# A change to a kernel

A Trainium2 kernel in raw Bass. Each change is traced through the code before it is run; then its result is given, and at the end why.

## The inputs

From the reference program:

~~~python
D_MODEL = 1024
BATCH = 1
SEQ = 512
DEPTH = 2
GRID_W = 64
CTX_LEN = 256
D_FF = 4 * D_MODEL
CONV_K = 4
CONV_LEFT = 2
GDN_HEADS = 4
GDN_DK = 128
GDN_DV = 128
GDN_W = GDN_HEADS * GDN_DK
GDN_CHUNK = 64
LRU_W = D_MODEL - GDN_HEADS * GDN_DV
LRU_BLOCKS = 8
LRU_BW = LRU_W // LRU_BLOCKS
LRU_C = 8.0
EV_IN = 4 * GDN_W + 4 * GDN_HEADS + 2 * LRU_W
DIFF_HEADS = 8
DIFF_D = D_MODEL // DIFF_HEADS // 2
DIFF_DV = 2 * DIFF_D
Q_BLOCK = 128
ROPE_THETA = 10000.0
N_EVEN = (DEPTH + 1) // 2
N_ODD = DEPTH // 2
DEEPNORM_ALPHA = (2 * DEPTH) ** 0.25
DEEPNORM_BETA = (8 * DEPTH) ** -0.25
NORM_EPS = 1e-6
kernel_name = 'hybrid_gdn_rglru_diffattn_prefix_trunk'
F32 = jnp.float32
~~~

The reference program's inputs, by name, type and shape:

~~~text
x: float32 [1, 512, 1024]
c: float32 [1, 1024]
ctx: float32 [1, 256, 1024]
c_ctx: float32 [1024]
ada_w: float32 [2, 1024, 6144]
ada_b: float32 [2, 6144]
ln_g: float32 [2, 2, 1024]
ln_b: float32 [2, 2, 1024]
mlp_w1: float32 [2, 1024, 4096]
mlp_w2: float32 [2, 4096, 1024]
mix_w_out: float32 [2, 1024, 1024]
ev_w_in: float32 [1, 1024, 3088]
ev_qkv_conv: float32 [1, 4, 1536]
ev_a_log: float32 [1, 2, 4]
ev_dt_bias: float32 [1, 2, 4]
ev_gdn_norm: float32 [1, 128]
ev_lru_conv_w: float32 [1, 4, 512]
ev_lru_conv_b: float32 [1, 512]
ev_lru_gate_w: float32 [1, 2, 2, 8, 64, 64]
ev_lru_gate_b: float32 [1, 2, 2, 512]
ev_lru_lambda: float32 [1, 2, 512]
od_w_qkv: float32 [1, 1024, 3072]
od_lambda: float32 [1, 4, 64]
od_subln: float32 [1, 128]
~~~

## The kernel

This version passes the check below. Parts that the changes do not touch are left out, as marked.

~~~python
import math
from contextlib import ExitStack
import numpy as np
import concourse.bass as bass
from concourse import mybir
F32 = mybir.dt.float32
F32R = mybir.dt.float32r
ACT = mybir.ActivationFunctionType
ALU = mybir.AluOpType
AX = mybir.AxisListType
P = 128
D = 1024
KD = D // P
CTX, LAT = 256, 512
TOK = CTX + LAT
NT = TOK // P
DFF = 4 * D
HEADS = 4
GAP = 2
CW = TOK + GAP
LO = CTX + GAP
EPS = 1e-6
ALPHA = 4 ** 0.25
LAM_INIT = 0.8 - 0.6 * math.exp(-0.3)
QC, KC, VC, ZC, AC, XC, GC = 0, 512, 1024, 1536, 2048, 2064, 2576
GELU0 = math.sqrt(2 / math.pi)
GELU1 = GELU0 * 0.044715
LEVELS = 6
BWD_TILE = [1, 0, 5, 4, 3, 2]
PIECES = [(0, CTX, 0), (CTX, TOK, 1)]
# ... lines 31 to 59 left out
CG_CUM, CG_LAST, CG_ROW, CG_INCL, CG_LEV = 0, 2, 4, 8, 10
NG = 10 + 2 * LEVELS
def trunk(nc, I, out, dbg=None):
    with ExitStack() as ctx:
        def at(name, kb, shape, dt=F32):
            return nc.alloc_sbuf_tensor_at(name, shape, dt, offset=int(kb * 1024))
        def sems(names):
            return [ctx.enter_context(nc.semaphore(n)) for n in names.split()]
        ident = at("ident", 2, [P, P])
# ... lines 69 to 71 left out
        ada = at("ada", 3.75, [P, 96, 2])
        convw = at("convw", 4.5, [P, 48])
        sil = at("sil", 4.75, [P, 2, KD])
# ... lines 75 to 78 left out
        onesD = at("onesD", 5.25, [P, P])
        eps2 = at("eps2", 5.8125, [P, 2])
        hT = at("hT", 6, [P, KD, TOK])
        raw = at("raw", 30, [P, 2, KD, 256])
        whi = at("whi", 46, [P, 2, KD, P], F32R)
        wlo = at("wlo", 54, [P, 2, KD, P], F32R)
        uhi = at("uhi", 62, [P, KD, TOK], F32R)
        ulo = at("ulo", 86, [P, KD, TOK], F32R)
        uf = at("uf", 110, [P, 2, TOK])
        xtok = at("xtok", 116, [P, NT, D])
        aw = at("aw", 140, [P, 2, KD, 512])
        arow = at("arow", 172, [2, 2, 512])
        rowsA = at("rowsA", 177, [P, P])
        rowsB = at("rowsB", 177.5, [P, P])
        rowsC = at("rowsC", 178, [P, P])
        adab = at("adab", 178.5, [P, 96])
        zT = at("zT", 116, [P, 4, TOK])
        gT = at("gT", 128, [P, 4, TOK])
        xrT = at("xrT", 140, [P, 4, CW])
        qtok = at("qtok", 152.5, [P, NT, HEADS, P])
        ktok = at("ktok", 164.5, [P, NT, HEADS, P])
        vtok = at("vtok", 176.5, [P, NT, HEADS, P])
        cbuf = at("cbuf", 188.5, [P, 2, CW + 3])
        ybuf = at("ybuf", 194.75, [P, 2, CW])
        tbuf = at("tbuf", 201, [P, 2, CW])
# ... lines 104 to 134 left out
        S = at("S", 140, [P, 8, P])
# ... lines 136 to 164 left out
        lrow = at("lrow", 195.5, [P, 2 * P])
        otok = at("otok", 116, [P, 4, D])
        G = ctx.enter_context(nc.psum_tensor("G", [P, 4, 512], F32))
        X = ctx.enter_context(nc.psum_tensor("X", [P, 4, 512], F32))
        Gf = G[:].rearrange("p a b -> p (a b)")
        Xf = X[:].rearrange("p a b -> p (a b)")
        (const_in, ones_ready, rows_in, cols_in, x_in, sil_t, sil_ready, rows_mm, prm_ready, tr_x, h0_ready) = sems(
            "const_in ones_ready rows_in cols_in x_in sil_t sil_ready rows_mm prm_ready tr_x h0_ready")
        ada_in = sems("ada_in0 ada_in1")
        (ada_mm, ada_row, ada_col, ada_ready) = sems("ada_mm ada_row ada_col ada_ready")
        (uf_ready, uhi_ready, ulo_ready) = sems("uf_ready uhi_ready ulo_ready")
        raw_in = sems("raw_in0 raw_in1")
        (w_hi, w_lo, mm_done, evac_done, res_done) = sems("w_hi w_lo mm_done evac_done res_done")
        (pad_zero, conv_step, tanh_done, silu_done, tr_done, tok_done, z_tanh, z_done, g_sq, g_in, g_tanh, g_done) = sems(
            "pad_zero conv_step tanh_done silu_done tr_done tok_done z_tanh z_done g_sq g_in g_tanh g_done")
        (wab_in, wab_hi, wab_lo, ab_mm, ab_ready, bc_in) = sems("wab_in wab_hi wab_lo ab_mm ab_ready bc_in")
        (dve_chain, act_chain, act_small, dve_small, cum_mm, gates_mm, gates_ready, gate_tanh, lru_at, lru_w, lru_sqrt, lru_y,
         gw_zero, gw_in) = sems(
            "dve_chain act_chain act_small dve_small cum_mm gates_mm gates_ready gate_tanh lru_at lru_w lru_sqrt lru_y gw_zero gw_in")
# ... lines 184 to 200 left out
        U_OUT0, U_MLP0, U_QKV, U_OUT1, U_MLP1, U_END = 24, 32, 96, 120, 128, 192
        R_OUT0, R_MLP0, R_OUT1, R_MLP1 = 0, 8, 40, 48
        E_QKV = 24
        EV_COLS = [c + 256 * t for c, n in ((QC, 6), (XC, 2), (ZC, 2), (GC, 2)) for t in range(n)]
        def pair_source(n):
            def view(w, r0, c0):
                return w[r0:r0 + D, c0:c0 + 256].rearrange("(k p) n -> p k n", p=P)
            u = 2 * n
            if u < U_OUT0:
                return view(I["ev_w_in"][0], 0, EV_COLS[n])
            if u < U_MLP0:
                return view(I["mix_w_out"][0], 0, 256 * (n - U_OUT0 // 2))
            if U_QKV <= u < U_OUT1:
                j = n - U_QKV // 2
                return view(I["od_w_qkv"][0], 0, (D + 256 * j) if j < 8 else 256 * (j - 8))
            if U_OUT1 <= u < U_MLP1:
                return view(I["mix_w_out"][1], 0, 256 * (n - U_OUT1 // 2))
            layer, m = (0, n - U_MLP0 // 2) if u < U_QKV else (1, n - U_MLP1 // 2)
            quarter, j = m // 8, m % 8
            if j < 4:
                return view(I["mlp_w1"][layer], 0, D * quarter + 256 * j)
            return view(I["mlp_w2"][layer], D * quarter, 256 * (j - 4))
        block = ctx.enter_context(nc.Block())
        def small(o, n):
            return sm[:, o:o + n]
        abS = small(0, 96).rearrange("p (t w d h) -> p t w d h", t=6, w=2, d=2)
        spx = small(96, 56)
        spa, spz, sps, spp, spm = (small(152 + 56 * q, 56) for q in range(5))
        gS = small(432, 48)
        bS = small(480, 48)
        gamS = small(528, 48)
        glS = small(576, 48)
# ... lines 233 to 241 left out
        def m3(ap, a):
            return ap.rearrange("p (t r) -> p t r", t=a)
        def bc_cols(ap4):
            return ap4.unsqueeze(2).to_broadcast([P, 4, P])
        def bc_mask(ap):
            return ap.unsqueeze(1).to_broadcast([P, 4, P])
        ADA_LAT, ADA_CTX = 0, 1
        def adacol(layer, q, k, who):
            return ada[:, layer * 48 + q * 8 + k, who:who + 1]
        def half_of(d, s):
            return s if d == 0 else 1 - s
        def tile_of(d, p):
            return p if d == 0 else BWD_TILE[p]
        @block.sync
        def _(sp):
            sp.dma_start(ident[:], I["c_eye"]).then_inc(const_in, 16)
            sp.dma_start(cols[:, 0], I["c"][0].rearrange("(p j) -> p j", p=P)).then_inc(cols_in, 16)
            sp.dma_start(cols[:, 1], I["c_ctx"].rearrange("(p j) -> p j", p=P)).then_inc(cols_in, 16)
            def load_ada(n):
                if n >= 2:
                    sp.wait_ge(ada_mm, n - 1)
                sp.dma_start(aw[:, n % 2], I["ada_w"][n // 12].rearrange("(p j) n -> p j n", p=P)[
                    :, :, (n % 12) * 512:(n % 12 + 1) * 512]).then_inc(ada_in[n % 2], 16)
            load_ada(0)
            sp.dma_start(xtok[:, 0:2], I["ctx"][0].rearrange("(t p) d -> p t d", p=P)).then_inc(x_in, 16)
            sp.dma_start(xtok[:, 2:6], I["x"][0].rearrange("(t p) d -> p t d", p=P)).then_inc(x_in, 16)
            load_ada(1)
            sp.dma_start(rowsA[0:32], I["ln_g"].rearrange("l j (k p) -> (l j k) p", p=P)).then_inc(rows_in, 16)
            sp.dma_start(rowsA[32:64], I["ln_b"].rearrange("l j (k p) -> (l j k) p", p=P)).then_inc(rows_in, 16)
            sp.dma_start(rowsA[64:112], I["ev_qkv_conv"].rearrange("a t (k p) -> (a t k) p", p=P)).then_inc(rows_in, 16)
            sp.dma_start(rowsB[0:16], I["ev_lru_conv_w"].rearrange("a t (k p) -> (a t k) p", p=P)).then_inc(rows_in, 16)
            sp.dma_start(rowsB[16:20], I["ev_lru_conv_b"].rearrange("a (k p) -> (a k) p", p=P)).then_inc(rows_in, 16)
            sp.dma_start(rowsB[20:36], I["ev_lru_gate_b"].rearrange("a d g (k p) -> (a d g k) p", p=P)).then_inc(rows_in, 16)
            sp.dma_start(rowsB[36:44], I["ev_lru_lambda"].rearrange("a d (k p) -> (a d k) p", p=P)).then_inc(rows_in, 16)
            sp.dma_start(rowsB[44:45], I["ev_gdn_norm"]).then_inc(rows_in, 16)
            sp.dma_start(rowsB[45:46], I["od_subln"]).then_inc(rows_in, 16)
            sp.dma_start(rowsC[0:96], I["ada_b"].rearrange("l (k p) -> (l k) p", p=P)).then_inc(rows_in, 16)
            for n in range(2, 24):
                load_ada(n)
            sp.wait_ge(ulo_ready, 8)
            sp.dma_start(wab[:], I["ev_w_in"][0][:, AC:AC + 16].rearrange("(k p) n -> p k n", p=P)).then_inc(wab_in, 16)
            sp.dma_start(albc, I["ev_a_log"].rearrange("a d h -> a (d h)").to_broadcast([P, 8])).then_inc(bc_in, 16)
            sp.dma_start(dtbc, I["ev_dt_bias"].rearrange("a d h -> a (d h)").to_broadcast([P, 8])).then_inc(bc_in, 16)
            def load_pair(n):
                if n >= 2:
                    sp.wait_ge(w_lo, 2 * (n - 1))
                sp.dma_start(raw[:, n % 2], pair_source(n)).then_inc(raw_in[n % 2], 16)
            for n in range(U_OUT0 // 2):
                load_pair(n)
            sp.wait_ge(gw_zero, 1)
            for e in range(2):
                for d in range(2):
                    for g in range(2):
                        sp.dma_start(gw[64 * e:64 * e + 64, (2 * d + g) * 4:(2 * d + g) * 4 + 4, 64 * e:64 * e + 64],
                                     I["ev_lru_gate_w"][0, d, g].rearrange("(c e) i j -> e i c j", e=2)[e]).then_inc(gw_in, 16)
            sp.wait_ge(w_lo, U_OUT0)
            sp.dma_start(gc[:], I["c_gdn"]).then_inc(gc_in, 16)
            sp.wait_ge(o_y, 4)
            for n in range(U_OUT0 // 2, U_QKV // 2 + 2):
                load_pair(n)
            sp.wait_ge(ln_h, 16)
            sp.dma_start(rc[:], I["c_rope"]).then_inc(rope_in, 16)
            sp.dma_start(lrow[:], I["od_lambda"].rearrange("a r d -> a (r d)").to_broadcast([P, 256])).then_inc(lam_in, 16)
            for n in range(U_QKV // 2 + 2, U_END // 2):
                load_pair(n)
            for t in range(4):
                sp.wait_ge(fin_ready, 2 * (t + 1))
                sp.dma_start(out[0, t * P:(t + 1) * P, :], otok[:, t]).then_inc(out_done, 16)
            sp.wait_ge(out_done, 64)
        @block.gpsimd
        def _(pool):
            nc.gpsimd.memset(ones[:], 1.0).then_inc(ones_ready, 1)
            nc.gpsimd.memset(eps2[:], EPS / ALPHA ** 2).then_inc(ones_ready, 1)
            nc.gpsimd.memset(onesD[:], 1.0 / D).then_inc(ones_ready, 1)
            pool.wait_ge(ada_ready, 6)
            pool.wait_ge(ulo_ready, 8)
            nc.gpsimd.memset(cbuf[:], 0.0).then_inc(pad_zero, 1)
            pool.wait_ge(tok_done, 12)
            pool.wait_ge(conv_step, 64)
            nc.gpsimd.memset(gw[:], 0.0).then_inc(gw_zero, 1)
            pool.wait_ge(lru_y, 8)
            nc.gpsimd.memset(vn[0][:], 0.0).then_inc(state_zero, 1)
            nc.gpsimd.memset(vn[1][:], 0.0).then_inc(state_zero, 1)
            nc.gpsimd.memset(S[:], 0.0).then_inc(state_zero, 1)
            pool.wait_ge(gc_in, 16)
            for p in range(6):
                for d in range(2):
                    n = 2 * p + d
                    t = tile_of(d, p)
                    pool.wait_ge(gd_exp, n + 1)
                    pool.wait_ge(qkT_ready, 12)
                    nc.gpsimd.tensor_tensor(qd[d][p % 2][:], qd[d][p % 2][:], qT[:, :, t * P:(t + 1) * P],
                                            ALU.mult).then_inc(gd_qd, 1)
                for lev in range(LEVELS):
                    for d in range(2):
                        n = 2 * p + d
                        pool.wait_ge(gd_at, n + 1)
                        if lev >= 2 or p > 0:
                            pool.wait_ge(lv_p, 2 * (LEVELS * p + lev - 2) + d + 1)
                        if lev == 2:
                            pool.wait_ge(lv_xt, 2 * LEVELS * p + d + 1)
                        nc.gpsimd.tensor_tensor(ot[d][lev % 2][:], att[d][:], bc_mask(gc[:, CG_LEV + 2 * lev + d]),
                                                ALU.mult).then_inc(lv_ot, 1)
                for d in range(2):
                    n = 2 * p + d
                    t = tile_of(d, p)
                    r = slice(4 * d, 4 * d + 4)
                    pool.wait_ge(gd_brow, n + 1)
                    nc.gpsimd.tensor_tensor(dg[d][:], ktok[:, t], bc_cols(m3(bES, 6)[:, p, r]), ALU.mult).then_inc(bk_ready, 1)
                    if p > 0:
                        pool.wait_ge(ch_o, 2 * p)
                    nc.gpsimd.tensor_tensor(kd[d][:], ktok[:, t], bc_cols(m3(glS, 6)[:, p, r]), ALU.mult).then_inc(kd_ready, 1)
                    nc.gpsimd.tensor_tensor(bv[d][:], vtok[:, t], bc_cols(m3(bS, 6)[:, p, r]), ALU.mult).then_inc(bv_ready, 1)
        @block.scalar
        def _(act):
            chain = [0]
            def link(ins):
                chain[0] += 1
                ins.then_inc(act_chain, 1)
                act.wait_ge(act_chain, chain[0])
            def split_hi(par, unit):
                act.wait_ge(raw_in[(par // 2) % 2], 16 * (unit // 4 + 1))
                if unit >= 2:
                    act.wait_ge(mm_done, unit - 1)
                nc.scalar.activation(whi[:, par % 2], raw[:, (par // 2) % 2, :, (par % 2) * P:(par % 2 + 1) * P],
                                     ACT.Copy).then_inc(w_hi, 1)
            def slot(par, piece):
                start, stop, bank = piece
                return G[:, 2 * (par % 2) + bank, 0:stop - start]
            act.wait_ge(cols_in, 32)
            nc.scalar.activation(silt[:], cols[:], ACT.Tanh, scale=0.5).then_inc(sil_t, 1)
            for k in range(KD):
                act.wait_ge(tr_x, k + 1)
                for pc_ in PIECES:
                    last = nc.scalar.activation(hT[:, k, pc_[0]:pc_[1]], slot(k, pc_), ACT.Copy)
                last.then_inc(h0_ready, 1)
            for n in range(24):
                act.wait_ge(ada_mm, n + 1)
                if n >= 2:
                    act.wait_ge(ada_col, n - 1)
                nc.scalar.activation(arow[:, n % 2], X[0:2, n % 2, :], ACT.Copy).then_inc(ada_row, 1)
            def round_u(m, k, span, units):
                act.wait_ge(uf_ready, 8 * m + k + 1)
                if units:
                    act.wait_ge(mm_done, units)
                nc.scalar.activation(uhi[:, k, span[0]:span[1]], uf[:, k % 2, span[0]:span[1]], ACT.Copy).then_inc(uhi_ready, 1)
            for k in range(KD):
                round_u(0, k, (0, TOK), 0)
            act.wait_ge(wab_in, 16)
            nc.scalar.activation(wabhi[:], wab[:], ACT.Copy).then_inc(wab_hi, 1)
            split_hi(0, 0)
            act.wait_ge(pad_zero, 1)
            for u in range(U_OUT0 + 2):
                if u + 1 < U_OUT0:
                    split_hi((u + 1) % 4, u + 1)
                if 1 <= u <= 12:
                    act.wait_ge(conv_step, 4 * u)
                    if u >= 3:
                        act.wait_ge(silu_done, u - 2)
                    nc.scalar.activation(tbuf[:, (u - 1) % 2], ybuf[:, (u - 1) % 2], ACT.Tanh).then_inc(tanh_done, 1)
                if 2 <= u <= 13:
                    act.wait_ge(tr_done, u - 1)
                    dst = (qtok, ktok, vtok)[(u - 2) // 4]
                    nc.scalar.activation(dst[:, :, (u - 2) % 4, :], Xf[:, 0:TOK].rearrange("p (t c) -> p t c", t=NT),
                                         ACT.Copy).then_inc(tok_done, 1)
                if u >= U_OUT0:
                    continue
                act.wait_ge(mm_done, u + 1)
                if u < 16:
                    if u >= 2:
                        act.wait_ge(conv_step, 4 * (u - 1))
                    nc.scalar.activation(cbuf[:, u % 2, 2:2 + CTX], slot(u, PIECES[0]), ACT.Copy)
                    nc.scalar.activation(cbuf[:, u % 2, 4 + CTX:4 + TOK], slot(u, PIECES[1]), ACT.Copy).then_inc(evac_done, 1)
                else:
                    dst = zT if u < 20 else gT
                    for pc_ in PIECES:
                        last = nc.scalar.activation(dst[:, u % 4, pc_[0]:pc_[1]], slot(u, pc_), ACT.Copy, scale=0.5)
# ... lines 419 to 483 left out
            for t in range(NT):
                for w, dst in ((0, qT), (1, kT)):
                    act.wait_ge(qkT_mm, 2 * t + w + 1)
                    nc.scalar.activation(dst[:, :, t * P:(t + 1) * P], X[:, w, :].rearrange("p (h c) -> p h c", h=4),
                                         ACT.Copy).then_inc(qkT_ready, 1)
            def chain_act(p, s):
                c = 2 * p + s
                act.wait_ge(ch_v, 2 * c + 1)
                act.wait_ge(state_zero, 3)
                if c >= 2:
                    act.wait_ge(ch_o, c - 1)
                h = 64 * half_of(0, s)
                nc.scalar.activation(vn[s][h:h + 64, 0:4], X[h:h + 64, 0, :].rearrange("p (r c) -> p r c", r=4),
                                     ACT.Copy).then_inc(ch_vnf, 1)
            for p in range(7):
                if p < 6:
# ... lines 500 to 510 left out
                for lev in range(LEVELS):
                    if p < 6 and lev > 0:
                        for d in range(2):
# ... lines 514 to 516 left out
                            nc.scalar.activation(pm[d][:], G[:, 2 * d, :].rearrange("p (r c) -> p r c", r=4),
                                                 ACT.Copy).then_inc(lv_pm, 1)
                    if p >= 1 and lev in (1, 3):
                        chain_act(p - 1, lev // 2)
# ... lines 521 to 556 left out
            def mlp(layer, q, span, u0, h0, last_quarter):
                base = u0 + 16 * q
                def split(j):
                    pair_uses = (u0 // 4 + 4 * q) + (j // 4) + 1
                    act.wait_ge(raw_in[(j // 2) % 2], 16 * pair_uses)
                    act.wait_ge(mm_done, base + (j - 1))
                    nc.scalar.activation(whi[:, j % 2], raw[:, (j // 2) % 2, :, (j % 2) * P:(j % 2 + 1) * P],
                                         ACT.Copy).then_inc(w_hi, 1)
                def round_h(j):
                    act.wait_ge(hh_done, h0 + 8 * q + (j + 3))
                    act.wait_ge(mm_done, base)
                    nc.scalar.activation(h1hi[:, j, span[0]:span[1]], hh[:, j % 2, span[0]:span[1]],
                                         ACT.Copy).then_inc(h1hi_done, 1)
                for j in range(8):
                    split(j + 1)
# ... lines 572 to 591 left out
            for u in range(U_QKV, U_OUT1):
# ... lines 593 to 595 left out
                if 9 <= j <= 16:
                    act.wait_ge(vtr_mm, j - 8)
                    nc.scalar.activation(v1[:, :, (j - 9) * P:(j - 8) * P], Xf[:, 1024:1024 + TOK].rearrange("p (t c) -> p t c", t=NT),
                                         ACT.Copy).then_inc(v_ready, 1)
                act.wait_ge(mm_done, u + 1)
                if j < 8:
                    if j >= 2:
                        act.wait_ge(kq_ready, j - 1)
                    nc.scalar.activation(k1[:, j, 0:CTX], slot(u, PIECES[0]), ACT.Copy)
                    nc.scalar.activation(kb[:, j % 2, CTX:TOK], slot(u, PIECES[1]), ACT.Copy).then_inc(evac_done, 1)
                elif j < 16:
                    act.wait_ge(kq_ready, min(8, j - 1))
                    if j >= 10:
                        act.wait_ge(vtr_mm, j - 9)
                    nc.scalar.activation(kb[:, j % 2, 0:CTX], slot(u, PIECES[0]), ACT.Copy)
                    nc.scalar.activation(kb[:, j % 2, CTX:TOK], slot(u, PIECES[1]), ACT.Copy).then_inc(evac_done, 1)
                else:
                    act.wait_ge(vtr_mm, min(8, j - 9))
                    if j >= 18:
                        act.wait_ge(kq_ready, j - 9)
                    nc.scalar.activation(kb[:, j % 2, CTX:TOK], slot(u, PIECES[1]), ACT.Copy, scale=0.125).then_inc(evac_done, 1)
            act.wait_ge(lam_ready, 1)
            nc.scalar.activation(nlam[:, 2:4], nlam[:, 0:2], ACT.Exp).then_inc(lam_ready, 1)
            for it in range(33):
# ... lines 620 to 626 left out
                if it >= 1:
                    i = it - 1
                    act.wait_ge(pt_mm, i + 1)
                    if i >= 2:
                        act.wait_ge(pv_mm, i - 1)
                    nc.scalar.activation(pT[:, i % 2], Xf[:, 0:TOK], ACT.Copy).then_inc(pt_ready, 1)
            for qt in range(4):
                act.wait_ge(o_ready, 32)
# ... lines 635 to 639 left out
            for k in range(KD):
                act.wait_ge(ot_mm, k + 1)
                nc.scalar.activation(y1[:, k], X[:, k % 2, :], ACT.Copy, scale=subg[:, 0:1]).then_inc(y1_ready, 1)
            act.wait_ge(y1_ready, 8)
            act.wait_ge(ot_mm, 8)
            for k in range(KD):
                nc.scalar.activation(uhi[:, k, CTX:TOK], y1[:, k], ACT.Copy).then_inc(uhi_ready, 1)
            for j in range(8):
                split_hi((j + 1) % 4, U_OUT1 + j + 1)
# ... lines 649 to 655 left out
            for t in range(4):
                for w in range(2):
                    act.wait_ge(fin_mm, 2 * t + w + 1)
                    nc.scalar.activation(otok[:, t, 512 * w:512 * w + 512], G[:, w, :], ACT.Copy).then_inc(fin_ready, 1)
        @block.vector
        def _(dve):
            V = nc.vector
            chain = [0]
            def link(ins):
                chain[0] += 1
                ins.then_inc(dve_chain, 1)
                dve.wait_ge(dve_chain, chain[0])
            def split_lo(par, unit):
                dve.wait_ge(w_hi, unit + 1)
                V.tensor_tensor(wlo[:, par % 2], raw[:, (par // 2) % 2, :, (par % 2) * P:(par % 2 + 1) * P],
                                whi[:, par % 2].bitcast(F32), ALU.subtract).then_inc(w_lo, 1)
            def modulate(ubase, layer, qs, span, ready, n_ready):
                def full(k):
                    dve.wait_ge(ready, n_ready + k + 1)
                    if ubase or k >= 2:
                        dve.wait_ge(ulo_ready, ubase + max(0, k - 1))
                    for s, e, bank in PIECES:
                        if s >= span[0]:
                            who = ADA_CTX if bank == 0 else ADA_LAT
                            last = V.tensor_scalar(uf[:, k % 2, s:e], hT[:, k, s:e], adacol(layer, qs + 1, k, who),
                                                   adacol(layer, qs, k, who), ALU.mult, ALU.add)
                    last.then_inc(uf_ready, 1)
                full(0)
                for k in range(KD):
                    if k + 1 < KD:
                        full(k + 1)
                    dve.wait_ge(uhi_ready, ubase + k + 1)
                    a, b = span
                    V.tensor_tensor(ulo[:, k, a:b], uf[:, k % 2, a:b], uhi[:, k, a:b].bitcast(F32),
                                    ALU.subtract).then_inc(ulo_ready, 1)
            dve.sem_inc(hh_done, 2)
            dve.sem_inc(h1lo_done, 2)
            dve.wait_ge(sil_t, 1)
            link(V.scalar_tensor_tensor(sil[:], silt[:], 1.0, cols[:], ALU.add, ALU.mult))
            V.tensor_scalar(sil[:], sil[:], 0.5, None, ALU.mult).then_inc(sil_ready, 1)
            dve.wait_ge(rows_mm, 3)
            V.tensor_scalar(prmA[:], X[:, 2, 0:112], 1.0, None, ALU.mult)
            V.tensor_scalar(prmB[:], X[:, 2, 112:158], 1.0, None, ALU.mult)
            V.tensor_scalar(adab[:], X[:, 2, 160:256], 1.0, None, ALU.mult).then_inc(prm_ready, 1)
            dve.wait_ge(prm_ready, 1)
            V.tensor_scalar(convw[:], prmA[:, 64:112], 0.5, None, ALU.mult)
            link(V.tensor_scalar(subg[:, 0:1], prmB[:, 45:46], 1.0 - LAM_INIT, None, ALU.mult))
            for layer in range(2):
                dve.wait_ge(ada_col, 12 * (layer + 1))
                cs = ada[:, 48 * layer:48 * layer + 48]
                V.tensor_tensor(cs, X[:, 2 + layer, 256 if layer == 0 else 0:(256 if layer == 0 else 0) + 96].rearrange("p (k w) -> p k w", w=2),
                                adab[:, 48 * layer:48 * layer + 48].unsqueeze(2).to_broadcast([P, 48, 2]), ALU.add).then_inc(ada_ready, 1)
                dve.wait_ge(ada_ready, 3 * layer + 1)
                cq = cs.rearrange("p (a q k) w -> p a q (k w)", a=2, q=3)
                V.tensor_scalar(cq[:, :, 1], cq[:, :, 1], 1.0, None, ALU.add).then_inc(ada_ready, 1)
                V.tensor_scalar(cq[:, :, 2], cq[:, :, 2], 1.0 / ALPHA, None, ALU.mult).then_inc(ada_ready, 1)
            dve.wait_ge(ada_ready, 6)
            modulate(0, 0, 0, (0, TOK), h0_ready, 0)
            dve.wait_ge(wab_hi, 1)
            V.tensor_tensor(wablo[:], wab[:], wabhi[:].bitcast(F32), ALU.subtract).then_inc(wab_lo, 1)
            split_lo(0, 0)
            for u in range(U_OUT0 + 1):
                if u + 1 < U_OUT0:
                    split_lo((u + 1) % 4, u + 1)
                if 1 <= u <= 12:
                    dve.wait_ge(tanh_done, u)
                    V.scalar_tensor_tensor(ybuf[:, (u - 1) % 2], tbuf[:, (u - 1) % 2], 1.0, ybuf[:, (u - 1) % 2],
                                           ALU.add, ALU.mult).then_inc(silu_done, 1)
                if u < 16:
                    dve.wait_ge(evac_done, u + 1)
                    if 2 <= u < 12:
                        dve.wait_ge(tr_done, u - 1)
                    y = ybuf[:, u % 2] if u < 12 else xrT[:, u - 12]
                    for tap in range(4):
# ... lines 730 to 819 left out
            def v4(ap):
                return ap.rearrange("p (r c) -> p r c", r=4)
# ... lines 822 to 918 left out
            def residual(unit, par, f, layer, qg, span, rbase):
                dve.wait_ge(mm_done, unit + 1)
                for s, e, bank in PIECES:
                    if s >= span[0]:
                        who = ADA_CTX if bank == 0 else ADA_LAT
                        last = V.scalar_tensor_tensor(hT[:, f, s:e], G[:, 2 * (par % 2) + bank, 0:e - s],
                                                      adacol(layer, qg, f, who), hT[:, f, s:e], ALU.mult, ALU.add)
                last.then_inc(res_done, 1)
            def layer_norm(c, span, rbase):
# ... lines 928 to 938 left out
                for k in range(KD):
                    V.tensor_tensor(hT[:, k, a:b], hT[:, k, a:b], lrs[:, a:b], ALU.mult).then_inc(ln_xn, 1)
            def mlp(layer, q, span, u0, h0, rbase, last_quarter):
                base = u0 + 16 * q
                a, b = span
                def split(j):
                    dve.wait_ge(w_hi, base + (j + 1))
                    V.tensor_tensor(wlo[:, j % 2], raw[:, (j // 2) % 2, :, (j % 2) * P:(j % 2 + 1) * P],
                                    whi[:, j % 2].bitcast(F32), ALU.subtract).then_inc(w_lo, 1)
                def low_h(j):
                    dve.wait_ge(h1hi_done, h0 + 8 * q + (j + 1))
                    V.tensor_tensor(h1lo[:, j, a:b], hh[:, j % 2, a:b], h1hi[:, j, a:b].bitcast(F32),
                                    ALU.subtract).then_inc(h1lo_done, 1)
                for j in range(8):
                    split(j + 1)
# ... lines 954 to 1004 left out
            for it in range(34):
                def maximum(m):
                    dve.wait_ge(sc_mm, 2 * it + m + 1)
                    if it >= 2:
                        dve.wait_ge(ex_ready, 2 * (it - 2) + m + 1)
                    V.tensor_reduce(nmx[:, it % 2, m:m + 1], Gf[:, 1024 * m:1024 * m + TOK], AX.X, ALU.max,
                                    negate=True).then_inc(mx_ready, 1)
                if it < 32:
                    maximum(0)
# ... lines 1014 to 1037 left out
            for qt in range(4):
                v = oo[:, qt].rearrange("p (h c) -> p h c", h=8)
                V.tensor_tensor(v, v, ors[:, 1, 8 * qt:8 * qt + 8].unsqueeze(2).to_broadcast([P, 8, P]), ALU.mult).then_inc(on_ready, 1)
            for k in range(KD):
                dve.wait_ge(uhi_ready, 32 + k + 1)
                V.tensor_tensor(ulo[:, k, CTX:TOK], y1[:, k], uhi[:, k, CTX:TOK].bitcast(F32), ALU.subtract).then_inc(ulo_ready, 1)
            for j in range(8):
                split_lo((j + 1) % 4, U_OUT1 + j + 1)
                residual(U_OUT1 + j, j, j, 1, 2, (CTX, TOK), R_OUT1)
            layer_norm(2, (CTX, TOK), R_OUT1)
            modulate(40, 1, 3, (CTX, TOK), ln_h, 16)
            with dve.Fori(0, 3) as q:
                mlp(1, q, (CTX, TOK), U_MLP1, 32, R_MLP1, False)
            mlp(1, 3, (CTX, TOK), U_MLP1, 32, R_MLP1, True)
            layer_norm(3, (CTX, TOK), R_MLP1 + 24)
        @block.tensor
        def _(pe):
            mm = nc.tensor.matmul
            tr = nc.tensor.transpose
            def gemm(par, w_ready, src_hi, src_lo, span, k_waits=None):
                pe.wait_ge(w_lo, w_ready)
                pieces = [x for x in PIECES if x[0] >= span[0]]
                for k in range(KD):
                    if k_waits is not None:
                        pe.wait_ge(k_waits[0], k_waits[1] + k)
                    for w, x, first, final in ((whi, src_hi, True, False), (whi, src_lo, False, False), (wlo, src_hi, False, True)):
                        for s, e, bank in pieces:
                            last = mm(G[:, 2 * (par % 2) + bank, 0:e - s], w[:, par % 2, k], x[:, k, s:e],
                                      start=(k == 0 and first), stop=(k == KD - 1 and final))
                last.then_inc(mm_done, 1)
            pe.wait_ge(const_in, 16)
            pe.wait_ge(ones_ready, 3)
            pe.wait_ge(x_in, 32)
            for k in range(KD):
                if k >= 2:
                    pe.wait_ge(h0_ready, k - 1)
                for t in range(NT):
                    bank, col = (0, t * P) if t < 2 else (1, (t - 2) * P)
                    last = tr(G[:, 2 * (k % 2) + bank, col:col + P], xtok[:, t, k * P:(k + 1) * P], ident[:])
                last.then_inc(tr_x, 1)
            pe.wait_ge(rows_in, 160)
            tr(X[:, 2, 0:112], rowsA[0:112], ident[0:112, 0:112]).then_inc(rows_mm, 1)
            tr(X[:, 2, 112:158], rowsB[0:46], ident[0:46, 0:46]).then_inc(rows_mm, 1)
            tr(X[:, 2, 160:256], rowsC[0:96], ident[0:96, 0:96]).then_inc(rows_mm, 1)
            pe.wait_ge(prm_ready, 1)
            pe.wait_ge(sil_ready, 1)
            for n in range(25):
                if n < 24:
                    pe.wait_ge(ada_in[n % 2], 16 * (n // 2 + 1))
                    if n >= 2:
                        pe.wait_ge(ada_row, n - 1)
                    for k in range(KD):
                        last = mm(X[0:2, n % 2, :], sil[:, :, k], aw[:, n % 2, k], start=(k == 0), stop=(k == KD - 1))
                    last.then_inc(ada_mm, 1)
                if n >= 1:
                    pe.wait_ge(ada_row, n)
                    for w in range(4):
                        i = (n - 1) * 4 + w
                        o = (256 if i < 48 else 0) + 2 * (i % 48)
                        last = mm(X[:, 2 + i // 48, o:o + 2], arow[:, (n - 1) % 2, w * P:(w + 1) * P], ident[0:2, 0:2],
                                  start=True, stop=True)
                    last.then_inc(ada_col, 1)
            def gates_ab():
                pe.wait_ge(wab_lo, 1)
                for t in range(NT):
                    for k in range(KD):
                        for w, x, a, b in ((wabhi, uhi, True, False), (wabhi, ulo, False, False), (wablo, uhi, False, True)):
                            last = mm(X[:, 2, 16 * t:16 * t + 16], x[:, k, t * P:(t + 1) * P], w[:, k],
                                      start=(k == 0 and a), stop=(k == KD - 1 and b))
                last.then_inc(ab_mm, 1)
            pe.wait_ge(ada_ready, 6)
            for u in range(U_OUT0):
                if u >= 2:
                    pe.wait_ge(evac_done, u - 1)
                gemm(u, u + 1, uhi, ulo, (0, TOK), (ulo_ready, 1) if u == 0 else None)
                if 2 <= u <= 13:
                    pe.wait_ge(silu_done, u - 1)
                    if u >= 3:
                        pe.wait_ge(tok_done, u - 2)
                    for t in range(NT):
                        o = t * P if t < 2 else LO + (t - 2) * P
                        last = tr(Xf[:, t * P:(t + 1) * P], ybuf[:, (u - 2) % 2, o:o + P], ident[:])
                    last.then_inc(tr_done, 1)
            gates_ab()
# ... lines 1122 to 1162 left out
            def four(bank, lhs, rhs, sem):
                for r in range(4):
                    last = mm(G[:, bank, r * P:(r + 1) * P], lhs(r), rhs(r), start=True, stop=True)
                last.then_inc(sem, 1)
# ... lines 1167 to 1210 left out
            for p in range(7):
                if p < 6:
                    for d in range(2):
# ... lines 1214 to 1217 left out
                        else:
                            pe.wait_ge(lv_xt, 2 * (LEVELS * p - 1) + d + 1)
                        mm(G[:, 2 * d, :], ones[:], dg[d][:], start=True, stop=True).then_inc(gd_row, 1)
                    if p == 0:
                        pe.wait_ge(qkT_ready, 12)
# ... lines 1223 to 1228 left out
                    for d in range(2):
                        pe.wait_ge(gd_diag, 4 * p + 2 + d + 1)
                        pe.wait_ge(gd_diff, 2 * p + d + 1)
                        mm(G[:, 2 * d, :], ones[:], dg[d][:], start=True, stop=True).then_inc(gd_brow, 1)
                    for d in range(2):
                        t = tile_of(d, p)
# ... lines 1235 to 1280 left out
            def layer_norm(c, span, rbase):
                pieces = [x for x in PIECES if x[0] >= span[0]]
                for k in range(KD):
                    pe.wait_ge(res_done, rbase + k + 1)
                    for s, e, bank in pieces:
                        last = mm(X[:, bank, 0:e - s], onesD[:], hT[:, k, s:e], start=(k == 0), stop=(k == KD - 1))
                last.then_inc(ln_mean, 1)
                for k in range(KD):
                    pe.wait_ge(ln_sq, 8 * c + k + 1)
                    for s, e, bank in pieces:
                        last = mm(X[:, 2 + bank, 0:e - s], onesD[:], lsq[:, k % 2, s:e], start=(k == 0), stop=(k == KD - 1))
                    last.then_inc(ln_var, 1)
# ... lines 1293 to 1388 left out
_INS = ["x", "c", "ctx", "c_ctx", "ada_w", "ada_b", "ln_g", "ln_b", "mlp_w1", "mlp_w2", "mix_w_out", "ev_w_in",
        "ev_qkv_conv", "ev_a_log", "ev_dt_bias", "ev_gdn_norm", "ev_lru_conv_w", "ev_lru_conv_b", "ev_lru_gate_w",
        "ev_lru_gate_b", "ev_lru_lambda", "od_w_qkv", "od_lambda", "od_subln"]
def kernel(**inputs):
# ... lines 1393 to 1399 left out
    args = {n: nc.dram_tensor(f"in_{n}_dram", a.shape, mybir.dt.from_np(a.dtype), kind="ExternalInput").ap()
            for n, a in arrays.items()}
    out = nc.dram_tensor("out_0_dram", (1, LAT, D), F32, kind="ExternalOutput").ap()
# ... lines 1403 to 1406 left out
~~~

## The check

Each version is built for the chip and then run in the instruction-level simulator with its race detector on. The run must end, and the outputs must be finite and agree with the reference within bounds. A version can fail by a data race, a semaphore race, a deadlock, NaN or inf, wrong values, a read of memory that it has not written, or a refusal by the build. The simulator fills memory that was never written with NaN and refuses most reads of bytes that still belong to an earlier tile.

## Change 1, to the kernel above

~~~diff
--- before.py
+++ after.py
@@ -85,13 +85,17 @@
         uhi = at("uhi", 62, [P, KD, TOK], F32R)
         ulo = at("ulo", 86, [P, KD, TOK], F32R)
         uf = at("uf", 110, [P, 2, TOK])
+        adab = at("adab", 1.125, [P, 96])
+        csp = at("csp", 1.5, [P, KD, 4], F32R)
         xtok = at("xtok", 116, [P, NT, D])
         aw = at("aw", 140, [P, 2, KD, 512])
         arow = at("arow", 172, [2, 2, 512])
         rowsA = at("rowsA", 177, [P, P])
         rowsB = at("rowsB", 177.5, [P, P])
         rowsC = at("rowsC", 178, [P, P])
-        adab = at("adab", 178.5, [P, 96])
+        araw = at("araw", 116, [P, 2, KD, P])
+        ahi = at("ahi", 124, [P, 2, KD, P], F32R)
+        alo = at("alo", 132, [P, 2, KD, P], F32R)
         zT = at("zT", 116, [P, 4, TOK])
         gT = at("gT", 128, [P, 4, TOK])
         xrT = at("xrT", 140, [P, 4, CW])
@@ -171,6 +175,8 @@
         (const_in, ones_ready, rows_in, cols_in, x_in, sil_t, sil_ready, rows_mm, prm_ready, tr_x, h0_ready) = sems(
             "const_in ones_ready rows_in cols_in x_in sil_t sil_ready rows_mm prm_ready tr_x h0_ready")
         ada_in = sems("ada_in0 ada_in1")
+        araw_in = sems("araw_in0 araw_in1")
+        (csp_hi, csp_lo, a_hi, a_lo, a_mm) = sems("csp_hi csp_lo a_hi a_lo a_mm")
         (ada_mm, ada_row, ada_col, ada_ready) = sems("ada_mm ada_row ada_col ada_ready")
         (uf_ready, uhi_ready, ulo_ready) = sems("uf_ready uhi_ready ulo_ready")
         raw_in = sems("raw_in0 raw_in1")
@@ -220,6 +226,11 @@
             if j < 4:
                 return view(I["mlp_w1"][layer], 0, D * quarter + 256 * j)
             return view(I["mlp_w2"][layer], D * quarter, 256 * (j - 4))
+        ADA0 = 4
+        ADA1 = 16
+        ADAN = 96 - ADA1
+        ADA_PER = 5
+        assert ADAN == 16 * ADA_PER
         block = ctx.enter_context(nc.Block())
         def small(o, n):
             return sm[:, o:o + n]
@@ -276,7 +287,7 @@
             sp.dma_start(rowsB[44:45], I["ev_gdn_norm"]).then_inc(rows_in, 16)
             sp.dma_start(rowsB[45:46], I["od_subln"]).then_inc(rows_in, 16)
             sp.dma_start(rowsC[0:96], I["ada_b"].rearrange("l (k p) -> (l k) p", p=P)).then_inc(rows_in, 16)
-            for n in range(2, 24):
+            for n in range(2, ADA0):
                 load_ada(n)
             sp.wait_ge(ulo_ready, 8)
             sp.dma_start(wab[:], I["ev_w_in"][0][:, AC:AC + 16].rearrange("(k p) n -> p k n", p=P)).then_inc(wab_in, 16)
@@ -286,7 +297,23 @@
                 if n >= 2:
                     sp.wait_ge(w_lo, 2 * (n - 1))
                 sp.dma_start(raw[:, n % 2], pair_source(n)).then_inc(raw_in[n % 2], 16)
-            for n in range(U_OUT0 // 2):
+            def load_atile(i):
+                if i >= 2:
+                    sp.wait_ge(a_lo, i - 1)
+                n = ADA1 + i
+                sp.dma_start(araw[:, i % 2], I["ada_w"][n // 48].rearrange("(p j) n -> p j n", p=P)[
+                    :, :, (n % 48) * P:(n % 48 + 1) * P]).then_inc(araw_in[i % 2], 16)
+            load_pair(0)
+            load_pair(1)
+            load_atile(0)
+            load_atile(1)
+            for u in range(16):
+                if u % 2 == 0 and u // 2 + 2 < U_OUT0 // 2:
+                    load_pair(u // 2 + 2)
+                for i in range(ADA_PER * u, ADA_PER * (u + 1)):
+                    if i + 2 < ADAN:
+                        load_atile(i + 2)
+            for n in range(10, U_OUT0 // 2):
                 load_pair(n)
             sp.wait_ge(gw_zero, 1)
             for e in range(2):
@@ -313,9 +340,12 @@
             nc.gpsimd.memset(ones[:], 1.0).then_inc(ones_ready, 1)
             nc.gpsimd.memset(eps2[:], EPS / ALPHA ** 2).then_inc(ones_ready, 1)
             nc.gpsimd.memset(onesD[:], 1.0 / D).then_inc(ones_ready, 1)
-            pool.wait_ge(ada_ready, 6)
+            pool.wait_ge(ada_ready, 2)
             pool.wait_ge(ulo_ready, 8)
             nc.gpsimd.memset(cbuf[:], 0.0).then_inc(pad_zero, 1)
+            for i in range(ADAN):
+                pool.wait_ge(a_hi, i + 1)
+                nc.gpsimd.tensor_tensor(alo[:, i % 2], araw[:, i % 2], ahi[:, i % 2].bitcast(F32), ALU.subtract).then_inc(a_lo, 1)
             pool.wait_ge(tok_done, 12)
             pool.wait_ge(conv_step, 64)
             nc.gpsimd.memset(gw[:], 0.0).then_inc(gw_zero, 1)
@@ -375,7 +405,9 @@
                 for pc_ in PIECES:
                     last = nc.scalar.activation(hT[:, k, pc_[0]:pc_[1]], slot(k, pc_), ACT.Copy)
                 last.then_inc(h0_ready, 1)
-            for n in range(24):
+            act.wait_ge(sil_ready, 1)
+            nc.scalar.activation(csp[:, :, 0:2], sil[:].rearrange("p w k -> p k w"), ACT.Copy).then_inc(csp_hi, 1)
+            for n in range(ADA0):
                 act.wait_ge(ada_mm, n + 1)
                 if n >= 2:
                     act.wait_ge(ada_col, n - 1)
@@ -389,16 +421,27 @@
                 round_u(0, k, (0, TOK), 0)
             act.wait_ge(wab_in, 16)
             nc.scalar.activation(wabhi[:], wab[:], ACT.Copy).then_inc(wab_hi, 1)
+            def ada_hi(i):
+                act.wait_ge(araw_in[i % 2], 16 * (i // 2 + 1))
+                if i >= 2:
+                    act.wait_ge(a_mm, i - 1)
+                nc.scalar.activation(ahi[:, i % 2], araw[:, i % 2], ACT.Copy).then_inc(a_hi, 1)
             split_hi(0, 0)
             act.wait_ge(pad_zero, 1)
             for u in range(U_OUT0 + 2):
                 if u + 1 < U_OUT0:
                     split_hi((u + 1) % 4, u + 1)
+                if u < 16:
+                    for i in range(2):
+                        ada_hi(ADA_PER * u + i)
                 if 1 <= u <= 12:
                     act.wait_ge(conv_step, 4 * u)
                     if u >= 3:
                         act.wait_ge(silu_done, u - 2)
                     nc.scalar.activation(tbuf[:, (u - 1) % 2], ybuf[:, (u - 1) % 2], ACT.Tanh).then_inc(tanh_done, 1)
+                if u < 16:
+                    for i in range(2, ADA_PER):
+                        ada_hi(ADA_PER * u + i)
                 if 2 <= u <= 13:
                     act.wait_ge(tr_done, u - 1)
                     dst = (qtok, ktok, vtok)[(u - 2) // 4]
@@ -693,6 +736,9 @@
             dve.wait_ge(sil_t, 1)
             link(V.scalar_tensor_tensor(sil[:], silt[:], 1.0, cols[:], ALU.add, ALU.mult))
             V.tensor_scalar(sil[:], sil[:], 0.5, None, ALU.mult).then_inc(sil_ready, 1)
+            dve.wait_ge(csp_hi, 1)
+            V.tensor_tensor(csp[:, :, 2:4], sil[:].rearrange("p w k -> p k w"), csp[:, :, 0:2].bitcast(F32),
+                            ALU.subtract).then_inc(csp_lo, 1)
             dve.wait_ge(rows_mm, 3)
             V.tensor_scalar(prmA[:], X[:, 2, 0:112], 1.0, None, ALU.mult)
             V.tensor_scalar(prmB[:], X[:, 2, 112:158], 1.0, None, ALU.mult)
@@ -700,16 +746,12 @@
             dve.wait_ge(prm_ready, 1)
             V.tensor_scalar(convw[:], prmA[:, 64:112], 0.5, None, ALU.mult)
             link(V.tensor_scalar(subg[:, 0:1], prmB[:, 45:46], 1.0 - LAM_INIT, None, ALU.mult))
-            for layer in range(2):
-                dve.wait_ge(ada_col, 12 * (layer + 1))
-                cs = ada[:, 48 * layer:48 * layer + 48]
-                V.tensor_tensor(cs, X[:, 2 + layer, 256 if layer == 0 else 0:(256 if layer == 0 else 0) + 96].rearrange("p (k w) -> p k w", w=2),
-                                adab[:, 48 * layer:48 * layer + 48].unsqueeze(2).to_broadcast([P, 48, 2]), ALU.add).then_inc(ada_ready, 1)
-                dve.wait_ge(ada_ready, 3 * layer + 1)
-                cq = cs.rearrange("p (a q k) w -> p a q (k w)", a=2, q=3)
-                V.tensor_scalar(cq[:, :, 1], cq[:, :, 1], 1.0, None, ALU.add).then_inc(ada_ready, 1)
-                V.tensor_scalar(cq[:, :, 2], cq[:, :, 2], 1.0 / ALPHA, None, ALU.mult).then_inc(ada_ready, 1)
-            dve.wait_ge(ada_ready, 6)
+            dve.wait_ge(ada_col, ADA0)
+            V.tensor_tensor(ada[:, 0:ADA1], X[:, 2, 256:256 + 2 * ADA1].rearrange("p (k w) -> p k w", w=2),
+                            adab[:, 0:ADA1].unsqueeze(2).to_broadcast([P, ADA1, 2]), ALU.add).then_inc(ada_ready, 1)
+            dve.wait_ge(ada_ready, 1)
+            V.tensor_scalar(ada[:, KD:2 * KD], ada[:, KD:2 * KD], 1.0, None, ALU.add).then_inc(ada_ready, 1)
+            dve.wait_ge(ada_ready, 2)
             modulate(0, 0, 0, (0, TOK), h0_ready, 0)
             dve.wait_ge(wab_hi, 1)
             V.tensor_tensor(wablo[:], wab[:], wabhi[:].bitcast(F32), ALU.subtract).then_inc(wab_lo, 1)
@@ -717,6 +759,19 @@
             for u in range(U_OUT0 + 1):
                 if u + 1 < U_OUT0:
                     split_lo((u + 1) % 4, u + 1)
+                if u == 16:
+                    dve.wait_ge(a_mm, ADAN)
+                    cs = ada[:, ADA1:]
+                    pa = X[:, 3, 0:4 * ADAN].rearrange("p (k w) -> p k w", w=4)
+                    V.tensor_tensor(cs, pa[:, :, 0:2], adab[:, ADA1:].unsqueeze(2).to_broadcast([P, ADAN, 2]),
+                                    ALU.add).then_inc(ada_ready, 1)
+                    dve.wait_ge(ada_ready, 3)
+                    V.tensor_tensor(cs, pa[:, :, 2:4], cs, ALU.add).then_inc(ada_ready, 1)
+                    dve.wait_ge(ada_ready, 4)
+                    cq = ada[:].rearrange("p (a k) w -> p a (k w)", a=12)
+                    V.tensor_scalar(cq[:, 4:12:3], cq[:, 4:12:3], 1.0, None, ALU.add).then_inc(ada_ready, 1)
+                    V.tensor_scalar(cq[:, 2:12:3], cq[:, 2:12:3], 1.0 / ALPHA, None, ALU.mult).then_inc(ada_ready, 1)
+                    dve.wait_ge(ada_ready, 6)
                 if 1 <= u <= 12:
                     dve.wait_ge(tanh_done, u)
                     V.scalar_tensor_tensor(ybuf[:, (u - 1) % 2], tbuf[:, (u - 1) % 2], 1.0, ybuf[:, (u - 1) % 2],
@@ -1054,7 +1109,17 @@
         def _(pe):
             mm = nc.tensor.matmul
             tr = nc.tensor.transpose
-            def gemm(par, w_ready, src_hi, src_lo, span, k_waits=None):
+            def ada_tile(i):
+                pe.wait_ge(a_lo, i + 1)
+                for k in range(KD):
+                    hi = lambda: mm(X[:, 3, 4 * i:4 * i + 4], ahi[:, i % 2, k], csp[:, k, 0:4], start=(k == 0),
+                                    stop=(k == KD - 1), skip_group_check=True)
+                    lo = lambda: mm(X[:, 3, 4 * i:4 * i + 2], alo[:, i % 2, k], csp[:, k, 0:2], start=False, stop=False,
+                                    skip_group_check=True)
+                    for product in ((hi, lo) if k == 0 else (lo, hi)):
+                        last = product()
+                last.then_inc(a_mm, 1)
+            def gemm(par, w_ready, src_hi, src_lo, span, k_waits=None, between=None):
                 pe.wait_ge(w_lo, w_ready)
                 pieces = [x for x in PIECES if x[0] >= span[0]]
                 for k in range(KD):
@@ -1064,6 +1129,8 @@
                         for s, e, bank in pieces:
                             last = mm(G[:, 2 * (par % 2) + bank, 0:e - s], w[:, par % 2, k], x[:, k, s:e],
                                       start=(k == 0 and first), stop=(k == KD - 1 and final))
+                    if between is not None and KD - 1 - ADA_PER <= k < KD - 1:
+                        ada_tile(between + k - (KD - 1 - ADA_PER))
                 last.then_inc(mm_done, 1)
             pe.wait_ge(const_in, 16)
             pe.wait_ge(ones_ready, 3)
@@ -1081,8 +1148,8 @@
             tr(X[:, 2, 160:256], rowsC[0:96], ident[0:96, 0:96]).then_inc(rows_mm, 1)
             pe.wait_ge(prm_ready, 1)
             pe.wait_ge(sil_ready, 1)
-            for n in range(25):
-                if n < 24:
+            for n in range(ADA0 + 1):
+                if n < ADA0:
                     pe.wait_ge(ada_in[n % 2], 16 * (n // 2 + 1))
                     if n >= 2:
                         pe.wait_ge(ada_row, n - 1)
@@ -1093,8 +1160,8 @@
                     pe.wait_ge(ada_row, n)
                     for w in range(4):
                         i = (n - 1) * 4 + w
-                        o = (256 if i < 48 else 0) + 2 * (i % 48)
-                        last = mm(X[:, 2 + i // 48, o:o + 2], arow[:, (n - 1) % 2, w * P:(w + 1) * P], ident[0:2, 0:2],
+                        o = 256 + 2 * i
+                        last = mm(X[:, 2, o:o + 2], arow[:, (n - 1) % 2, w * P:(w + 1) * P], ident[0:2, 0:2],
                                   start=True, stop=True)
                     last.then_inc(ada_col, 1)
             def gates_ab():
@@ -1105,11 +1172,13 @@
                             last = mm(X[:, 2, 16 * t:16 * t + 16], x[:, k, t * P:(t + 1) * P], w[:, k],
                                       start=(k == 0 and a), stop=(k == KD - 1 and b))
                 last.then_inc(ab_mm, 1)
-            pe.wait_ge(ada_ready, 6)
+            pe.wait_ge(ada_ready, 2)
+            pe.wait_ge(csp_lo, 1)
             for u in range(U_OUT0):
                 if u >= 2:
                     pe.wait_ge(evac_done, u - 1)
-                gemm(u, u + 1, uhi, ulo, (0, TOK), (ulo_ready, 1) if u == 0 else None)
+                gemm(u, u + 1, uhi, ulo, (0, TOK), (ulo_ready, 1) if u == 0 else None,
+                     ADA_PER * u if u < 16 else None)
                 if 2 <= u <= 13:
                     pe.wait_ge(silu_done, u - 1)
                     if u >= 3:
~~~

### Trace

1. Diff by hunk.
 - Buffers: `adab` moves to 1.125 KiB. New are `csp` (1.5, F32R), `araw` (116), `ahi` (124) and `alo` (132), each of the last three [P,2,8,128].
 - Semaphores: `araw_in` x2, `csp_hi`, `csp_lo`, `a_hi`, `a_lo`, `a_mm`. Constants ADA0=4, ADA1=16, ADAN=80, ADA_PER=5.
 - SP: wide ada loads cut from 24 to 4; 80 tile loads interleaved with pairs 2..9.
 - Pool: waits `ada_ready` 2, then 80 subtracts into `alo`.
 - ACT: writes the high part of `csp`; 4 `arow` copies; five `ada_hi` per unit for u<16.
 - DVE: low part of `csp`; early ada for 16 columns; the other 80 at u==16.
 - PE: `ada_tile` inside gemm on X bank 3; short ada loop; waits `ada_ready` 2 and `csp_lo` 1.

2. Bytes near the bottom. `adab` is 96*4=384 B, so 1.125..1.5 KiB. `csp` is 8*4*4=128 B, so 1.5..1.625. `ident` starts at 2. No printed buffer lies below 2 KiB; lines 69 to 71 and 104 to 134 are left out, so an unseen tenant cannot be excluded or assumed. The move is needed: `vtok` (176.5 up) covers 178.5 and is written from u=10, while `adab` is now read at u==16.

3. Tile buffers. Each is 2*8*128*4=8192 B: 116..124, 124..132, 132..140, exactly under `xtok`. Last `xtok` reads are the transposes behind `tr_x`. SP reaches `load_atile(0)` after `sp.wait_ge(ulo_ready, 8)`, which follows `h0_ready` 8, hence `tr_x` 8. ACT itself waited `tr_x` 8 before any `ahi` write, and Pool writes `alo` after `a_hi`. Closed.

4. Do `zT`/`gT` (116..140) overwrite tiles still in use? First write is ACT at u=16 after `mm_done` 17. PE runs tiles 75..79 inside gemm 15, and each waits `a_lo`; the last waits `a_lo` 80. The Trainium skill says matmuls start and complete in program order, so `mm_done` 17 implies `a_mm` 80, which implies Pool's last read of `araw` and `ahi`. Closed.

5. Slot reuse. SP load i waits `a_lo` i-1, meaning Pool has subtracted tile i-2 after ACT read it. ACT `ada_hi(i)` waits `a_mm` i-1, so PE is done with tile i-2 (and Pool, since PE waited `a_lo` i-1). Pool's `alo[i%2]` write waits `a_hi` i+1, which carries that same `a_mm`. PE's `a_lo` i+1 carries `a_hi` i+1. Each `araw_in` parity has one DMA in flight; counts are 16*(i//2+1): i=0 gives 16, i=78 gives 640. No increment can stand in for another.

6. Deadlock, first trip. Pool passes `ulo_ready` 8 without PE's gemm and sets `pad_zero`. ACT u=0: `split_hi(1,1)`, `ada_hi(0)`, `ada_hi(1)`, then `ada_hi(2)` waits `araw_in[0]` 32 and `a_mm` 1. SP: pair 2 waits `w_lo` 2, given by DVE u=0 from `w_hi` 2; then load 2 waits `a_lo` 1. PE gemm 0 gives tiles 0..4 after k=2..6; tile 0 needs only `a_lo` 1. ACT finishes `ada_hi(4)` with `a_mm` 3, PE finishes, `mm_done` 1 releases evacuation. Runs through.

7. Middle trip, u=6. ACT `split_hi(7)` needs pair 3, loaded at SP u=2. `ada_hi(30)` and `(31)` wait `a_mm` 29 and 30, both from gemm 5; araw 30 and 31 were loaded at SP u=5, the last waiting `a_lo` 30. Tanh waits `conv_step` 24 from DVE u=5. SP u=6 loads pair 5 on `w_lo` 8, from DVE u=6's `split_lo(7)`, whose `w_hi` 8 was ACT's first act at u=6. Then loads 32..36 follow `a_lo` 31..35. `ada_hi(32)` waits `a_mm` 31, the first tile of gemm 6, which needs `evac_done` 5 and `w_lo` 7 (DVE u=5). ACT's `tr_done` 5 wait comes after all five `ada_hi`, so gemm 6 can end; its transpose needs `silu_done` 5 from DVE u=5. No cycle.

8. Last trip, u=15. SP loads 77..79, the last on `a_lo` 78; then pairs 10 and 11 wait `w_lo` 18 and 20. Pair 10 is needed by ACT at u=19, while `w_lo` 18 comes from DVE u=16, after which DVE waits `a_mm` 80 (gemm 15). Pool then leaves its loop and meets `tok_done` 12 and `conv_step` 64, which need nothing from Pool any more. Closed.

9. Early ordering: does ACT's `csp` copy block DVE? DVE waits `csp_hi` before `prm_ready`. ACT reaches the copy after `tr_x` 8, produced by PE before it waits `prm_ready`; `sil_ready` precedes DVE's wait. DVE's own read of `sil` is ordered through `sil_ready` to `csp_hi`. Closed.

10. PSUM bank 3. Columns reach 4*79+4=320, within 512. Is one tile's start flag harmful to earlier tiles? By the Trainium skill's PSUM page it clears written bits of the bank, not data; tiles 0..i-1 are finished, and no other group is open in bank 3 (gemm is in G, transposes in Xf 0:768, that is banks 0 and 1, `gates_ab` in bank 2). At k=0 `hi` starts all four columns, then `lo` adds to two; later k adds with start False. Had `lo` gone first at k=0 it would have been cleared; the `k == 0` branch prevents that. Columns 0:2 get ahi*chi+alo*chi, 2:4 get ahi*clo.

11. Bank conflicts. DVE's bank 3 read waits `a_mm` 80. Later PE users follow gemm 23, which needs `w_lo` 24 from DVE u=22, after the u==16 block and its `ada_ready` 6 wait. DVE's bank 2 read waits `ada_col` 4, and PE waits `ada_ready` 2 before proceeding. Clean.

12. Values. `ada_w` rows (p j) match `cols` (p j); tile n is column block n of 48 per layer, so 16+i lands on `ada[:, 16+i]`. The early 16 cover shift and scale of the first modulate; `ada[:, 8:16]` gets +1. Later groups `4:12:3` are 4, 7, 10 and `2:12:3` are 2, 5, 8, 11; group 1 is already done. That equals the removed q=1 and q=2 work. `ada_ready` counts 1..6 match waits 1, 2, 3, 4, 6. The remaining readers of `ada` run after u==16 on DVE.

13. Legality. Pool touches only SBUF (`araw`, `ahi`, `alo`). DVE's sum takes one PSUM input. Matmul operands are F32R on both sides, 128x128 stationary, 4 or 2 moving columns. `alo` is an F32R output from Pool, where the printed split used DVE; the Trainium skill does not say that Pool may not. `skip_group_check` is a builder argument not shown elsewhere in the printed lines, so a small risk stays.

14. Weighing. No ordering, count, index or bank fault was found. The riskiest new access is the `zT` write over `ahi`, closed by `act.wait_ge(mm_done, u + 1)` at u=16 behind tile 79's `pe.wait_ge(a_lo, i + 1)`. Residual doubt is the unseen space below 2 KiB and builder acceptance. The forecast is a pass.

Verdict before the run: it passes the check (chance of passing: 85 in 100).

### Result

The version passed the check.

## Why change 1 passed

A near version deadlocked:

~~~text
DeadlockException: Deadlock detected!
simulate(): machine quiescent with 53 timeline(s) still parked — deadlock:
  core 0 I-1179: parked on SemWait { wait: SyncWait { sync_type: semaphore, id: 138, ant_name: Some("tr_done"), wait_mode: sem_ge_imm, wait_value: Some(1), wait_reg: None }, receive_overhead_ns: 8 }
  core 0 I-232: parked on SemWait { wait: SyncWait { sync_type: semaphore, id: 118, ant_name: Some("a_lo"), wait_mode: sem_ge_imm, wait_value: Some(13), wait_reg: None }, receive_overhead_ns: 0 }
[cut]
~~~

From that version to this one:

~~~diff
--- before.py
+++ after.py
@@ -440,4 +440,7 @@
                         act.wait_ge(silu_done, u - 2)
                     nc.scalar.activation(tbuf[:, (u - 1) % 2], ybuf[:, (u - 1) % 2], ACT.Tanh).then_inc(tanh_done, 1)
+                if u < 16:
+                    for i in range(2, ADA_PER):
+                        ada_hi(ADA_PER * u + i)
                 if 2 <= u <= 13:
                     act.wait_ge(tr_done, u - 1)
@@ -447,7 +450,4 @@
                 if u >= U_OUT0:
                     continue
-                if u < 16:
-                    for i in range(2, ADA_PER):
-                        ada_hi(ADA_PER * u + i)
                 act.wait_ge(mm_done, u + 1)
                 if u < 16:
~~~

The fragile place is the interleaving on ACT between `ada_hi` and the wait on `tr_done`. PE raises `tr_done` u-1 only after gemm u has ended, and from u=0 to 15 gemm u contains tiles 5u to 5u+4. Each tile waits `pe.wait_ge(a_lo, i + 1)`, which needs Pool's subtract, which needs ACT's `a_hi`. So all five `ada_hi` of unit u must stand before `act.wait_ge(tr_done, u - 1)`. The line that keeps this is `for i in range(2, ADA_PER):`, placed after the Tanh and before `if 2 <= u <= 13:`.

The near version had that loop after the `tr_done` block. At u=2 ACT had issued `ada_hi(10)` and `ada_hi(11)` and then waited `tr_done` 1. PE was in gemm 2 at tile 12, waiting `a_lo` 13. Tile 12's `a_hi` stood behind ACT's wait. The message shows waits with these two values: I-1179 on `tr_done` value 1 and I-232 on `a_lo` value 13. It names no engine, and SP's `load_atile(14)` waits on `a_lo` 13 as well, so I-232 may be SP's wait or PE's; by the code both are held by the same missing `ada_hi(12)`. Units 0 and 1 escape because the `tr_done` block begins at u=2.

The rule comes from the code: each engine's stream meets its waits in order, and the two waits form a cycle.

On a chip. No chip run of this version is shown, and a pass in the simulator leaves that open.

The trace in hindsight. The forecast was right. Step 7 decided it: "ACT's `tr_done` 5 wait comes after all five `ada_hi`, so gemm 6 can end" is the property that the near version lacks. It tested u=6; the near version stops at u=2, the first unit with that wait, and the same argument holds there. The pass settles two doubts that rested on unseen lines or builder behaviour: the space below 2 KiB in step 2, and `skip_group_check` with Pool's F32R output in step 13.

To carry over. When work that feeds one engine is spread through another engine's loop, check that every item the consumer needs inside a step is issued before the producer waits on a semaphore raised after that step, starting at the first trip where that wait appears.
